# A change to a kernel

A Trainium2 kernel in raw Bass. Each change is traced through the code before it is run; then its result is given, and at the end why.

## The inputs

From the reference program:

~~~python
D_MODEL = 1024
BATCH = 1
SEQ = 512
DEPTH = 1
CHUNK = 64
N_META = 16
EPS = 1e-6
POOL_WIDTH = 512
POOL_GROUPS = 4
POOL_GROUP_DIM = POOL_WIDTH // POOL_GROUPS
POOL_WINDOWS = (2, 4, 8, 16)
GLA_HEADS = 4
GLA_DK = 64
GLA_DV = 128
GLA_KEY = GLA_HEADS * GLA_DK
GLA_VAL = GLA_HEADS * GLA_DV
GLA_GATE_RANK = 16
GLA_TAU = 16.0
D_FF = 4 * D_MODEL
IN_SIZES = (POOL_WIDTH, GLA_KEY, GLA_KEY, GLA_VAL, GLA_VAL, GLA_GATE_RANK, D_MODEL, D_MODEL)
N_IN = sum(IN_SIZES)
IN_SPLITS = [int(s) for s in np.cumsum(IN_SIZES)[:-1]]
MEM_LEN = 256
D_MIX = D_MODEL
D_RWKV = D_MIX // 2
D_CONV = D_MIX - D_RWKV
RWKV_HEAD = 64
RWKV_HEADS = D_RWKV // RWKV_HEAD
CONV_WIDTH = 31
DECAY_LORA = 64
AAA_LORA = 64
MV_LORA = 32
GATE_LORA = 128
XA_HEADS = 4
XA_HEAD_DIM = D_MODEL // XA_HEADS
D_FF_2 = -(-8 * D_MODEL // (3 * 256)) * 256
RMS_EPS = 1e-6
LN_EPS = 1e-5
GN_EPS = 64e-5
DECAY_SCALE = math.exp(-0.5)
N_RWKV_COLS = 3 * D_RWKV + DECAY_LORA + AAA_LORA + GATE_LORA
def setup_inputs(seed=0):
    out = dict(first_inputs(seed))
    for name, value in second_inputs(seed + 1).items():
        if name != "x":
            out[name + "_2"] = value
    return out
def setup_inputs(seed=0):
    import zlib
    import numpy as np
    out = dict(_drawn_inputs(seed))
    spreads = {}
    factors = {'b_gate': 3.307, 'gla_norm': 2.672, 'conv_ln_b_2': 4.667, 'k_k_2': 5.777, 'lnx_b_2': 5.768}
    for name, (base, spread) in spreads.items():
        noise = np.random.default_rng([zlib.crc32(name.encode()), seed]).standard_normal(out[name].shape)
        drawn = base * np.exp(spread * noise) if base else spread * noise
        out[name] = __import__('jax').numpy.asarray(drawn.astype(out[name].dtype))
    for name, factor in factors.items():
        out[name] = (out[name] * factor).astype(out[name].dtype)
    return out
~~~

## The kernel

This version passes the check below. Parts that the changes do not touch are left out, as marked.

~~~python
import concourse.bass as bass
from concourse import mybir
from contextlib import ExitStack
import math
P = 128
UNIT = 2048
DECAY = math.exp(-0.5)
CSH = 26
LAST = {1: 30, 2: 30, 3: 30 - CSH}
PFIRST = 3
TURNS_2 = """
aaaallaaasasxaxxXaXaaxXxXsxxxXnnnnXsXXlnsyyyyYnnYnyYnnnnnnYYnnnnsnnyyyYlYnlYnnnnnnsnnlnnsnnnnwtnltttwt
# ... lines 13 to 17 left out
c.ggccp.ch.hphcgpg.cghcp.cg.p.gc.hpgmggcpcph.cpphgpc.gpchp.ppimhmipmchciicfgimipimpfcmcccmcggmipfifp
# ... lines 19 to 48 left out
def unit_list():
# ... lines 50 to 52 left out
    def pair(tag, w, c0, n, nk=8, r0=0):
        for i in range(n):
            t(tag, w, r0, nk, (c0 + 256 * i, c0 + 256 * i + 128))
# ... lines 56 to 98 left out
    def up(self, sem, key, by=1):
        self.total[sem] = self.total.get(sem, 0) + by
        self.value[key] = (sem, self.total[sem])
        return self.handle(sem), by
# ... lines 103 to 108 left out
class Dry:
# ... lines 110 to 112 left out
    tensor_tensor_scan = tensor_reduce = copy_predicated = tensor_copy = memset = reciprocal = op
    dma_start = then_inc = wait_ge = op
class Eng:
    def __init__(self, raw, letter, book, value):
        self.raw, self.letter, self.book, self.value, self.seen = raw, letter, book, value, {}
    def wait_ge(self, *keys):
        for key in keys:
# ... lines 120 to 122 left out
            if n > self.seen.get(sem, 0):
                self.seen[sem] = n
                self.raw.wait_ge(self.book.handle(sem), n)
    def up(self, *key):
        stage = key[1] if key[0] == "mm" else key[0]
        return self.book.up(self.letter + "_" + stage.split(".")[0], key)
    def landed(self, sem, *key):
        return self.book.up("d_" + sem, key, 16)
    def mm(self, out_, l, x, start=True, stop=True):
        return self.raw.matmul(out_, l, x, start=start, stop=stop)
    def tr(self, out_, in_, idn):
        return self.raw.transpose(out_, in_, idn)
    def act(self, out_, in_, fn, scale=1.0, bias=0.0):
        return self.raw.activation(out_, in_, fn, bias=bias, scale=scale)
    def cp(self, out_, in_, scale=1.0):
        return self.raw.activation(out_, in_, mybir.ActivationFunctionType.Copy, scale=scale)
    def tt(self, out_, a, b, o):
        return self.raw.tensor_tensor(out_, a, b, o)
    def ts(self, out_, a, s1, o1, s2=None, o2=None):
        if o2 is None:
            return self.raw.tensor_scalar(out_, a, s1, None, o1)
        return self.raw.tensor_scalar(out_, a, s1, s2, o1, o2)
    def stt(self, out_, a, s, b, o1, o2):
        return self.raw.scalar_tensor_tensor(out=out_, in0=a, scalar=s, in1=b, op0=o1, op1=o2)
    def dma(self, dst, src):
        return self.raw.dma_start(dst, src)
class Plan:
    def __init__(self):
        self.steps, self.bank, self.before = [], {}, {}
# ... lines 152 to 273 left out
def schedule():
# ... lines 275 to 281 left out
    def bg_gla():
# ... lines 283 to 297 left out
        for lv in range(7):
# ... lines 299 to 309 left out
            for tp in range(2):
                for par in range(2):
                    pl.take("M", "gla.sc", lv, 2 * tp + par)
                put("gla.score", lv, tp)
                for par in range(2):
                    pl.rel("M", "gla.sc", lv, 2 * tp + par)
# ... lines 316 to 387 left out
        K = ("t.a" if h else "t.a_m", 2 + j)
# ... lines 389 to 571 left out
    def bg_prep():
        for hp in range(4):
# ... lines 574 to 587 left out
            put("prep.kk", hp)
# ... lines 589 to 973 left out
def program(nc, wstream, vecs, cf, cu, xT, metaT, memT, pmix, gup, wau, gupg, out, x2s, kvs):
# ... lines 975 to 979 left out
    with ctx:
        def sb(name, shape, dt=f32):
            return ctx.enter_context(nc.sbuf_tensor(name, shape, dt))
        raw = [sb(f"raw{i}", [P, UNIT]) for i in range(2)]
# ... lines 984 to 1036 left out
        def mask4(name):
            return mask(name).unsqueeze(1).to_broadcast([P, 4, 128])
# ... lines 1039 to 1046 left out
        def v4(x):
            return x.rearrange("p (a b) -> p a b", b=128)
        def c64(x):
            return x.rearrange("p (a b) -> p a b", b=64)
        def ps(*key):
            return banks[pl.bank[key]]
# ... lines 1053 to 1096 left out
        SC = [F(62 + z) for z in range(4)]
# ... lines 1098 to 1112 left out
        def mem_hl(k):
            ks = slice((k % 2) * 256, (k % 2) * 256 + 256)
            return R(4 + k // 2)[:, ks], R(k // 2)[:, ks]
        def mem2_hl(k):
            ks = slice((k % 2) * 256, (k % 2) * 256 + 256)
# ... lines 1118 to 1144 left out
        CHUNKS = [(a, slice(64 * par, 64 * par + 64), slice(128 * a + 64 * par, 128 * a + 64 * par + 64),
                   slice(64 * a, 64 * a + 64)) for a in range(4) for par in range(2)]
        sg, at, TC, TD, kkv, kp, Pp, nB = F(38), F(39), F(65), F(66), F(67), F(69), F(0), F(1)
        Y1, M2, ND, SS = F(8), F(9), F(19), F(20)
        STAT = {
# ... lines 1150 to 1245 left out
        def tensor(e):
            def dense(n, j, b, k, x, N, done=None, c0=0):
                _, _, _, nk, _, w, _ = UNITS[n]
                b = b[0:w, c0:c0 + N]
# ... lines 1250 to 1258 left out
            def mm(n, j, i, half):
                tag, nk = UNITS[n][0], UNITS[n][3]
                K = ("t." + tag, i)
                if half == 0:
                    e.wait_ge(freed(*K))
                for k in range(nk // 2) if half == 0 else range(nk // 2, nk):
                    dense(n, j, ps(*K), k, operand(tag, i, k), 256 if tag == "km" else 512, K)
# ... lines 1266 to 1291 left out
                xh, xl = xw(k)
                parts_ = ((WH, xh, [("w.hi", n, c), ("in.xh", k), ("in.msh",)]), (WH, xl, [("in.x", k), ("in.ms",)]),
                          (WL, xh, [("w.lo", n, c)]))
                for i, (w, x, keys) in enumerate(parts_):
                    e.wait_ge(*keys)
                    for j in range(2):
                        for h in range(2):
                            K = ("t." + UNITS[n][0] + ("" if h else "_m"), i0 + j)
                            if k == 0 and i == 0:
                                e.wait_ge(freed(*K))
                            a = (2 * k + j) * 128
                            t = e.mm(ps(*K)[:, 0:264], w[n % 2][:, a:a + 128], x[:, 264 * h:264 * h + 264],
                                     start=(k == 0 and i == 0), stop=(k == 7 and i == 2))
                            if k == 7 and i == 2:
                                t.then_inc(*e.up("mm", *K))
            def kt(n, j, i, k):
                K = ("t." + UNITS[n][0], i)
                if k == 0:
                    e.wait_ge(freed(*K))
                dense(n, j, ps(*K), k, operand(UNITS[n][0], i, k), 512, K)
            def ko(n, i0, k):
                tag = UNITS[n][0]
                for j in range(2):
                    K = ("t." + tag, i0 + j)
                    if k == 0:
                        e.wait_ge(freed(*K))
                    dense(n, j, ps(*K), k, operand(tag, i0 + j, k), 256 if tag == "km" else 512, K)
            def rows(n, i, name, k0=0, k1=8):
                K = ("t." + UNITS[n][0], n, i)
                b = ps(*K)
                w = 16 if name == "m" else 128
                t0 = 0 if name == "m" else 128 * i
                if k0 == 0:
                    e.wait_ge(freed(*K))
                for k in range(k0, k1):
                    rh, rl = WH[n % 2][:, k * 256:k * 256 + 256], WL[n % 2][:, k * 256:k * 256 + 256]
                    if name == "m":
                        xh, xl = [x[:, 0:16] for x in xw(k)]
                        key = ("in.ms",)
                    else:
                        xh, xl, key = operand(UNITS[n][0], i, k)
                        xh, xl = xh[:, t0:t0 + w], xl[:, t0:t0 + w]
                    e.wait_ge(("w.lo", n, k // 4), key)
                    e.mm(b[0:w, 0:256], xh, rh, start=(k == 0), stop=False)
                    e.mm(b[0:w, 0:256], xh, rl, start=False, stop=False)
                    t = e.mm(b[0:w, 0:256], xl, rh, start=False, stop=(k == 7))
                if k1 == 8:
                    t.then_inc(*e.up("mm", *K))
            def cols(s):
                acc, tmps, _, rows_, m, _, _, _ = STAT[s]
                b = ps(s + ".c")
                e.wait_ge(freed(s + ".c"), acc_end(s), ("in.cf",))
                for i in range(nt_of(s)):
                    c = slice(i * 128, i * 128 + rows_)
                    t = e.mm(b[0:rows_, i:i + 1], acc[:, c], mat(m)[:, 0:1], stop=s not in LATE)
                    if s in LATE:
                        e.wait_ge((s + ".sq", 7))
                        t = e.mm(b[0:rows_, i:i + 1], tmps[7 % len(tmps)][:, c], mat(m)[:, 0:1], start=False)
                t.then_inc(*e.up("mm", s + ".c"))
            def spread(s):
                n = STAT[s][3]
                b, o = ps(s + ".s"), tn_of(s)
                e.wait_ge(freed(s + ".s"), (s + ".rt",))
                for i in range(nt_of(s)):
                    t = e.mm(b[:, i * 128:i * 128 + n], o[:, i:i + 1].to_broadcast([n, 128]), ident[0:n, 0:n])
                t.then_inc(*e.up("mm", s + ".s"))
            def idle(m):
                e.wait_ge(freed("idle"))
                for i in range(m):
                    e.mm(ps("idle")[:, 0:256], WH[0][:, 0:128], half(R(32), 0))
            def gla_gate(i, h):
                n0, n1, _, _ = gate_parts(i, h)
                e.wait_ge(freed("gla.g", i, h), ("t.lr", 0), ("t.lr_m", 0), ("in.gu",))
                e.mm(ps("gla.g", i, h)[:, 0:n1 - n0], gup_sb[:, i * 128:(i + 1) * 128],
                     lrs[:, n0:n1]).then_inc(*e.up("mm", "gla.g", i, h))
            def gla_score(lv, tp):
                kk = [F(57 + i) if lv < 6 else k_ap(i)[:, 16:528] for i in range(2)]
                qq = [F(51 + i) if lv < 6 else F(27 + i) for i in range(2)]
                for par in range(2):
                    e.wait_ge(freed("gla.sc", lv, 2 * tp + par))
# ... lines 1372 to 1384 stand in the diff
                for tt in range(4):
                    t = e.tr(b[:, tt * 128:(tt + 1) * 128], F(57 + i)[:, tt * 128:(tt + 1) * 128], ident)
                t.then_inc(*e.up("mm", "gla.kt", i))
            def gla_turnm(i):
                e.wait_ge(freed("gla.kmt", i), ("gla.km", i))
                e.tr(ps("gla.kmt", i)[0:16, 0:128], sm[:, 32 + 16 * i:48 + 16 * i],
                     ident).then_inc(*e.up("mm", "gla.kmt", i))
            def gla_state0():
                b = ps("gla.s", 0)
                vn = pl.base["v"]
                e.wait_ge(freed("gla.s", 0), ("gla.kmt", 1), ("t.v", vn[1], 4))
                for i in range(2):
                    for hh in range(2):
                        h = 2 * i + hh
                        t = e.mm(b[hh * 64:hh * 64 + 64, i * 128:(i + 1) * 128], khm[:, h * 64:h * 64 + 64],
                                 vmeta[:, h * 128:(h + 1) * 128])
                t.then_inc(*e.up("mm", "gla.s", 0))
            def gla_state(c):
                b, s0 = ps("gla.s", c + 1), 64 * (c % 2)
                e.wait_ge(freed("gla.s", c + 1))
                for i in range(2):
                    for hh in range(2):
                        h = 2 * i + hh
                        t = e.mm(b[hh * 64:hh * 64 + 64, i * 128:(i + 1) * 128],
                                 F(59 + i)[s0:s0 + 64, (c // 2) * 128 + hh * 64:(c // 2) * 128 + hh * 64 + 64],
                                 F(29 + c // 2)[s0:s0 + 64, h * 128:(h + 1) * 128])
                t.then_inc(*e.up("mm", "gla.s", c + 1))
            def gla_out(i):
                for hh in range(2):
                    e.wait_ge(freed("gla.o", 2 * i + hh))
                e.wait_ge(("gla.sc", 6, 3), ("gla.s", 7), ("gla.s", 0), ("gla.qh", 1))
                for tt in range(4):
                    cs = slice(tt * 128, (tt + 1) * 128)
                    for hh in range(2):
                        h = 2 * i + hh
                        e.mm(ps("gla.o", h)[:, cs], F(29 + tt)[:, h * 128:(h + 1) * 128],
                             SC[2 * (tt // 2) + hh][:, (2 * (tt % 2) + i) * 128:(2 * (tt % 2) + i + 1) * 128], stop=False)
                    for c in (2 * tt, 2 * tt + 1):
                        cs = slice(c * 64, (c + 1) * 64)
                        for hh in range(2):
                            rows_ = slice(hh * 64, hh * 64 + 64)
                            t = e.mm(ps("gla.o", 2 * i + hh)[:, cs], S(c, i)[rows_, :], F(51 + i)[rows_, cs], start=False,
                                     stop=(c % 2 == 1))
                            if c == 7:
                                t.then_inc(*e.up("mm", "gla.o", 2 * i + hh))
            def mix(g):
                e.wait_ge(freed("in.mx", g), ("in.pool", g), ("in.pm",))
                e.mm(ps("in.mx", g)[:, :], pmx[:, g * 128:(g + 1) * 128], F(43 + g)).then_inc(*e.up("mm", "in.mx", g))
            def conv_mean():
                b = ps("conv.mean")
                e.wait_ge(freed("conv.mean"), ("conv.g", 0, 30), ("conv.acc", 1), ("conv.acc", 2), ("conv.j",))
                for i in range(4):
                    t = e.mm(b[:, :], mat("ones512"), CO[i], start=(i == 0), stop=(i == 3))
                t.then_inc(*e.up("mm", "conv.mean"))
            def prep_gates(hp):
                hs = slice(hp * 128, (hp + 1) * 128)
                e.wait_ge(freed("prep.w", hp), p_key(12), ("prep.wau",))
                e.mm(ps("prep.w", hp)[:, :], wau_sb[0:64, hs], F(36)[0:64, :]).then_inc(*e.up("mm", "prep.w", hp))
                e.wait_ge(freed("prep.a", hp))
                e.mm(ps("prep.a", hp)[:, :], wau_sb[64:128, hs], F(36)[64:128, :]).then_inc(*e.up("mm", "prep.a", hp))
            def halves(b, src, two):
                for tt in range(4):
                    t = e.mm(b[:, 2 * tt:2 * tt + 2], src[:, tt * 128:(tt + 1) * 128], two)
                return t
            def per_head(b, cols_):
                for tt in range(4):
                    for hh in range(2):
                        t = e.mm(b[64 * hh:64 * hh + 64, tt * 128:(tt + 1) * 128],
                                 cols_[:, 2 * tt + hh:2 * tt + hh + 1].to_broadcast([P, 64]), ident)
                return t
            def turn(b, src):
                for tt in range(4):
                    cs = slice(tt * 128, (tt + 1) * 128)
                    t = e.tr(b[:, cs], src[:, cs], ident)
                return t
            def prep_norm(hp):
                e.wait_ge(freed("prep.n", hp), ("prep.q2", hp))
                halves(ps("prep.n", hp), TC, blk2).then_inc(*e.up("mm", "prep.n", hp))
            def prep_kn(hp):
                e.wait_ge(freed("prep.kn", hp), ("prep.pw", hp))
                per_head(ps("prep.kn", hp), tn[:, 36:44]).then_inc(*e.up("mm", "prep.kn", hp))
# ... lines 1466 to 1469 left out
                turn(ps("prep.vt", hp), F(VS[hp])).then_inc(*e.up("mm", "prep.vt", hp))
            def prep_turn(hp, c):
                e.wait_ge(freed("prep.t", hp, c), ("prep." + ("nB", "K", "P")[c], hp))
                turn(ps("prep.t", hp, c), (nB, F(KS[hp]), Pp)[c]).then_inc(*e.up("mm", "prep.t", hp, c))
            HALVES = (slice(0, 64), slice(64, 128))
# ... lines 1475 to 1477 left out
            def prod(what, lhs, rhs, hp):
# ... lines 1479 to 1481 left out
                for _, rows_, cs, bl in CHUNKS:
                    t = [e.mm(ps(K, hp, hh)[rows_, bl], lhs[hs, cs], rhs[hs, cs]) for hh, hs in enumerate(HALVES)]
                    if bl.stop == 256 and rows_.stop == 128:
# ... lines 1485 to 1495 left out
            def head_tz(hp, lv):
# ... lines 1497 to 1499 left out
                for a, rows_, _, bl in CHUNKS:
                    h = rows_.start // 64
                    t = [e.mm(ps(K, hp, hh, lv)[HALVES[h ^ hh], bl], head_bufs(hp, hh)[2][rows_, bl],
                              ident[rows_, rows_]) for hh in range(2)]
                    if (a, h) == (3, 1):
                        done2(t, K, hp, lv)
            def head_x(hp, lv):
# ... lines 1507 to 1509 left out
                for a, rows_, _, bl in CHUNKS:
                    h = rows_.start // 64
                    t = [e.mm(parts(ps(K, hp, hh, lv)[HALVES[h ^ hh], 32 * a:32 * a + 32], lv),
                              head_bufs(hp, hh)[1][rows_, bl],
                              later(head_bufs(hp, hh)[2][rows_, bl], lv)) for hh in range(2)]
                    if (a, h) == (3, 1):
                        done2(t, K, hp, lv)
            def head_z(hp, lv):
# ... lines 1518 to 1520 left out
                for a, rows_, _, bl in CHUNKS:
                    h = rows_.start // 64
                    t = [e.mm(ps(K, hp, hh, lv)[rows_, 32 * a:32 * a + 32], head_bufs(hp, hh)[3][HALVES[h ^ hh], bl],
# ... lines 1524 to 1526 left out
            def head_px(hp, hh):
# ... lines 1528 to 1530 left out
                for a, rows_, _, bl in CHUNKS:
                    t = e.mm(b[rows_, bl], PK[rows_, bl], Vt[rows_, a * 128 + s0:a * 128 + s0 + 64])
                t.then_inc(*e.up("mm", "head.px", hp, hh))
            def head_gh(hp, hh):
                s0 = 64 * hh
                _, _, Z, _, PX, _, _, _ = head_bufs(hp, hh)
                b, Pt = ps("head.gh", hp, hh), prep_bufs(hp)[3]
                e.wait_ge(freed("head.gh", hp, hh), ("head.z", hp, hh, 5), ("head.px", hp, hh))
                for a, rows_, _, bl in CHUNKS:
                    t = e.mm(b[rows_, a * 128:a * 128 + 64], Z[rows_, bl], Pt[rows_, a * 128 + s0:a * 128 + s0 + 64])
                for a, rows_, _, bl in CHUNKS:
                    t = e.mm(b[rows_, a * 128 + 64:a * 128 + 128], Z[rows_, bl], PX[rows_, bl])
                t.then_inc(*e.up("mm", "head.gh", hp, hh))
            def fin_y1(hp):
# ... lines 1545 to 1548 left out
                for a, rows_, _, bl in CHUNKS:
                    for hh in range(2):
                        _, _, _, _, _, _, QT, GH = head_bufs(hp, hh)
                        t = e.mm(ps("fin.y1", hp, rows_.start // 64)[64 * hh:64 * hh + 64, bl],
                                 GH[rows_, a * 128:a * 128 + 64], QT[rows_, bl])
# ... lines 1554 to 1565 left out
            def fin_n(hp):
# ... lines 1567 to 1569 left out
                for a in range(4):
                    now = [(par, hh) for a_, par, hh in STATE if a_ == a]
                    for par, hh in now:
                        kc = slice(a * 128 + 64 * hh, a * 128 + 64 * hh + 64)
                        e.mm(ps("fin.n", hp, par)[HALVES[hh], a * 64:(a + 1) * 64], Kt[HALVES[par], kc],
                             Vt[HALVES[par], kc], stop=False)
                    for par, hh in now:
                        kc = slice(a * 128 + 64 * hh, a * 128 + 64 * hh + 64)
# ... lines 1578 to 1589 left out
            def fin_yc(hp):
# ... lines 1591 to 1595 left out
                two = [(slice(64 * hh, 64 * hh + 64), *head_bufs(hp, hh)[5:8]) for hh in range(2)]
                for a, rows_, _, bl in CHUNKS:
                    o = ps("fin.yc", hp, rows_.start // 64)
                    for hs, RT, _, _ in two:
                        e.mm(o[hs, bl], Vt[rows_, a * 128 + hs.start:a * 128 + hs.stop], RT[rows_, bl], stop=False)
                    for hs, _, QT, GH in two:
                        t = e.mm(o[hs, bl], GH[rows_, a * 128 + 64:a * 128 + 128], QT[rows_, bl], start=False)
                t.then_inc(*e.up("mm", "fin.yc", hp))
            def fin_y(hp):
                b = ps("fin.y", hp)
                e.wait_ge(freed("fin.y", hp), ("fin.s", hp, 6), ("fin.y1", hp))
                for _, _, cs, _ in CHUNKS:
                    for hh in range(2):
                        hs = slice(64 * hh, 64 * hh + 64)
                        t = e.mm(b[hs, cs], SS[hs, cs], Y1[hs, cs])
# ... lines 1611 to 1616 left out
                halves(ps("fin.var", hp), ND, blk2).then_inc(*e.up("mm", "fin.var", hp))
            def fin_rs(hp):
                e.wait_ge(freed("fin.rs", hp), ("fin.pw", hp))
                per_head(ps("fin.rs", hp), tn[:, 44:52]).then_inc(*e.up("mm", "fin.rs", hp))
# ... lines 1621 to 1655 left out
        def scalar(e):
# ... lines 1657 to 1662 left out
            def piece(n, c):
                a, b = cut_list(n)[c]
                e.wait_ge(("w.in", n, c))
                e.cp(WH[n % 2][:, a:b], raw[n % 2][:, a:b]).then_inc(*e.up("w.hi", n, c))
            def split(n):
                for c, (a, b) in enumerate(cut_list(n)):
                    e.wait_ge(("w.in", n), used(n - 2))
                    e.cp(WH[n % 2][:, a:b], raw[n % 2][:, a:b]).then_inc(*e.up("w.hi", n, c))
# ... lines 1671 to 1908 left out
            def att_score(h, tt):
                c = 16 * (h % 2) + 4 * tt
                e.wait_ge(("att.mx", h, tt), ("mm", "t.wb", 7))
                e.raw.activation(pr_ap(h, tt), ps("att.s", h, tt)[:, 0:256], ACT.Exp, bias=sm[:, c:c + 1], scale=1.0,
# ... lines 1913 to 1950 left out
            run(e, {
# ... lines 1952 to 1957 left out
                "prep.decay": prep_decay, "prep.kk": prep_kk, "prep.v": prep_v, "prep.scale": prep_scale, "prep.shift": prep_shift,
# ... lines 1959 to 1964 left out
        def vector(e):
# ... lines 1966 to 1971 left out
            def split(n):
                for c, (a, b) in enumerate(cut_list(n)):
                    lo(("w.lo", n, c), WL[n % 2][:, a:b], raw[n % 2][:, a:b], WH[n % 2][:, a:b], "w.hi", n, c)
# ... lines 1975 to 1977 left out
            def piece(n, c):
                a, b = cut_list(n)[c]
                lo(("w.lo", n, c), WL[n % 2][:, a:b], raw[n % 2][:, a:b], WH[n % 2][:, a:b], "w.hi", n, c)
# ... lines 1981 to 1986 left out
                lo(("in.ms",), x_meta(1), mg, x_meta(0), "in.msh")
            def sq_in(k):
                if k:
                    acc, tmps = STAT["in.rs"][0], STAT["in.rs"][1]
                    e.wait_ge(("in.rs.sq", k), ("in.rs.acc", k - 1) if k > 1 else ("in.rs.sq", 0))
                    e.tt(acc, acc, tmps[k % len(tmps)], ADD).then_inc(*e.up("in.rs.acc", k))
            def sum_im():
                e.wait_ge(("in.msq",))
                e.raw.tensor_reduce(msq[:, :], mg2.rearrange("p k t -> p t k"), mybir.AxisListType.X,
                                    ADD).then_inc(*e.up("in.mq"))
            def cols(s):
                e.wait_ge(("mm", s + ".c"))
                e.ts(tn_of(s), ps(s + ".c")[0:STAT[s][3], 0:nt_of(s)], STAT[s][6], ADD).then_inc(*e.up(s + ".c"))
            def normed(tag, i, dst, rows_=P):
                b0, b1 = ps("t." + tag + "_m", i), ps("t." + tag, i)
                e.wait_ge(("mm", "t." + tag + "_m", i), ("in.rm.s",))
                e.tt(dst[:, 0:16], b0[0:rows_, 0:16], mrs[0:rows_, :], MUL)
                e.wait_ge(("in.rs.s",))
                e.tt(dst[:, 16:264], b0[0:rows_, 16:264], RSTD[0:rows_, 0:248], MUL).then_inc(*e.up("t." + tag + "_m", i))
                e.wait_ge(("mm", "t." + tag, i))
                e.tt(dst[:, 264:528], b1[0:rows_, 0:264], RSTD[0:rows_, 248:512], MUL).then_inc(*e.up("t." + tag, i))
            def ev_a(i):
                normed("a", i, a_ap(i))
            def ev_k(i):
                normed("k", i, k_ap(i))
            def ev_lr(i):
                normed("lr", i, lrs, 16)
            def ev_q(i):
                e.wait_ge(("mm", "t.q", i))
                e.stt(F(27 + i), ps("t.q", i)[:, :], 0.125, RSTD, MUL, MUL).then_inc(*e.up("t.q", i))
            def ev_v(n, i):
                uu = n - pl.base["v"][0]
                e.wait_ge(("mm", "t.v", n, i), ("in.rm.rt",) if i == 4 else ("in.rs.rt",))
                dst, m, s = (vmeta, 16, rcm) if i == 4 else (F(29 + i), P, rc4[:, i:i + 1])
                e.ts(dst[:, 256 * uu:256 * uu + 256], ps("t.v", n, i)[0:m, 0:256], s, MUL).then_inc(*e.up("t.v", n, i))
            def cu_():
                e.wait_ge(("in.cu",))
                e.raw.tensor_copy(U[:, :], cu_raw).then_inc(*e.up("in.U"))
            def pool(g):
                src = cur = a_ap(g)
                width = 1
                for s in range(g + 1):
                    n0 = 2 * width - 1
                    dst = F(47, 528) if s % 2 == 0 else F(47, 1056)[:, 528:1056]
                    if s == 0:
                        e.wait_ge(("t.a", g), ("t.a_m", g), ("in.pool", g - 1) if g else None)
                    else:
                        e.wait_ge(("in.pl", g, s - 1))
                    e.tt(dst[:, n0:528], cur[:, n0:528], cur[:, n0 - width:528 - width], ADD).then_inc(*e.up("in.pl", g, s))
                    cur, width = dst, 2 * width
                e.wait_ge(("in.pl", g, g))
                e.stt(F(43 + g), cur[:, 16:528], 1.0 / width, src[:, 16:528], MUL, SUB).then_inc(*e.up("in.pool", g))
            def gla_gate(i, h):
                n0, n1, _, yy = gate_parts(i, h)
                e.wait_ge(("gla.ab", i, h))
                e.ts(yy, ps("gla.g", i, h)[:, 0:n1 - n0], vec("b_gate", i), ADD, s2=0.0,
                     o2=MIN).then_inc(*e.up("gla.g", i, h))
            def gla_scan(i):
                for h in range(2):
                    n0, n1, xx, yy = gate_parts(i, h)
                    e.wait_ge(("gla.ln", i, h), ("gla.g", i, h))
                    e.tt(b_ap(i)[:, n0:n1], yy, xx, SUB).then_inc(*e.up("gla.bb", i, h))
                e.wait_ge(("gla.bb", i, 1), ("in.U",))
                e.raw.tensor_tensor_scan(bs(i), RS528, b_ap(i), 0.0, MUL, ADD).then_inc(*e.up("gla.b", i))
            def gla_zero():
                e.wait_ge(("gla.b", 1))
                for z in range(4):
                    e.raw.memset(SC[z], 0.0).then_inc(*e.up("gla.sc", -1, z))
            def gla_exp(lv, i):
                m = 32 >> lv
                v3 = bs(i, 16, 528).rearrange("p (a b) -> p a b", b=2 * m)
                ref = v3[:, :, m - 1:m].to_broadcast([P, 256 // m, 2 * m])
                d3 = Dm[i].rearrange("p (a b) -> p a b", b=2 * m)
                e.wait_ge(("gla.b", i))
                if lv:
                    e.wait_ge(("gla.fk", lv - 1, i), ("gla.fq", lv - 1, i))
                e.tt(d3, v3, ref, SUB).then_inc(*e.up("gla.d", lv, i))
            def gla_prod(lv, i):
                e.wait_ge(("gla.e", lv, i), ("t.q", i), ("mm", "gla.sc", lv - 1, 3) if lv else None)
                e.tt(F(51 + i), Dm[i], F(27 + i), MUL).then_inc(*e.up("gla.fq", lv, i))
# ... lines 2067 to 2074 stand in the diff
                sk = sm[:, 32 + 16 * i:48 + 16 * i]
                e.wait_ge(("gla.eb", i), ("mm", "gla.sc", 6, 3))
                e.tt(F(51 + i), Dm[i], F(27 + i), MUL).then_inc(*e.up("gla.qh", i))
                e.wait_ge(("gla.qh", i))
                e.tt(d3, v3, v3[:, :, 63:64].to_broadcast([P, 8, 64]), SUB).then_inc(*e.up("gla.dk", i))
                e.tt(sk, bs(i, 0, 16), bs(i, 15, 16).to_broadcast([P, 16]), SUB).then_inc(*e.up("gla.dm", i))
                e.wait_ge(("gla.ek", i))
                e.tt(F(57 + i), Dm[i], k_ap(i)[:, 16:528], MUL).then_inc(*e.up("gla.kh", i))
                e.wait_ge(("gla.em", i))
                e.tt(sk, sk, k_ap(i)[:, 0:16], MUL).then_inc(*e.up("gla.km", i))
            def gla_state(c):
                b = ps("gla.s", c + 1)
                e.wait_ge(("mm", "gla.s", c + 1), ("gla.s", c), ("gla.sa", c) if c else None, ("gla.se", 1))
                for i in range(2):
                    e.stt(S(c + 1, i), S(c, i), sm[:, 8 * i + c:8 * i + c + 1], b[:, i * 128:(i + 1) * 128],
                          MUL, ADD).then_inc(*e.up("gla.s" if i else "gla.sa", c + 1))
            def gla_norm(h):
                e.wait_ge((f"gla.n{h}.s",))
                e.stt(F(OS[h]), F(OS[h]), vec("gla_norm", h), F(60), MUL, MUL).then_inc(*e.up("gla.y", h))
            def mix(g):
                lo_scaled(("in.mx", g), R(39 + g), ps("in.mx", g)[:, :], vec("pool_scale", g), R(34 + g), "in.mxh", g)
            def ev_r(i):
                e.wait_ge(("mm", "t.r", i), ("mm", "t.po", 7))
                e.tt(F(34 + i), ps("t.r", i)[:, :], RSTD, MUL).then_inc(*e.up("t.r", i))
            def ev_ga(i):
                e.wait_ge(("mm", "t.ga", i), ("in.ya", i - 2) if i >= 2 else None)
                e.tt((TMP, TMP2)[i % 2], ps("t.ga", i)[:, :], RSTD, MUL).then_inc(*e.up("t.ga", i))
            def ev_gb(i):
                e.wait_ge(("mm", "t.gb", i), ("in.x", 7))
                e.tt(F(i), ps("t.gb", i)[:, :], RSTD, MUL).then_inc(*e.up("t.gb", i))
            def og(h):
                e.wait_ge(("gla.y", h), ("in.r", h))
                e.tt(F(OS[h]), F(OS[h]), F(34 + h), MUL).then_inc(*e.up("in.og", h))
                lo(("in.os", h), R(29 + h), F(OS[h]), R(62 + h), "in.oh", h)
            def ev_go(i):
                e.wait_ge(("mm", "t.go", i), ("in.gb", i))
                e.tt(F(i), ps("t.go", i)[:, :], F(i), MUL).then_inc(*e.up("t.go", i))
            def go_lo(i):
                lo(("in.m", i), R(16 + i), F(i), R(8 + i), "in.mh2", i)
            def ev_wo(i):
                e.wait_ge(("mm", "t.wo", i), ("in.xd2", i))
                e.tt(F(i), F(i), ps("t.wo", i)[:, :], ADD).then_inc(*e.up("t.wo", i))
                lo_scaled(("ffn.u", i), R(32 + i), F(i), vec("norm_ffn", i), R(24 + i), "ffn.uh", i)
            def gfg_():
                c = vcol("norm_final")
                g = vcol("norm_gains_2")
                e.tt(gfg, V[:, c:c + 8], V[:, g:g + 8], MUL).then_inc(*e.up("ffn.gfg"))
            def ev_f1(i):
                e.wait_ge(("mm", "t.f1", i), ("ffn.rs.s",), ("ffn.h", i - 2) if i >= 2 else None)
                e.stt(F(56 + i % 2), ps("t.f1", i)[:, :], 0.0, RSTD, MAX, MUL).then_inc(*e.up("t.f1", i))
            def ev_f2(i):
                q = i % 8
                if i < 8:
                    e.wait_ge(("ffn.rs.sq", q), ("ffn.u", q))
                else:
                    e.wait_ge(("t.f2", i - 8))
                e.wait_ge(("mm", "t.f2", i))
                e.tt(F(q), F(q), ps("t.f2", i)[:, :], ADD).then_inc(*e.up("t.f2", i))
                if i >= 24:
                    lo_scaled(("mid.x", q), R(16 + q), F(q), gfg[:, q:q + 1], R(8 + q), "mid.xh", q)
            def midb():
                cA, cB = tn_of("mid.a"), tn_of("mid.b")
                e.wait_ge(("mid.a.rt",), ("mid.b.c",))
                e.tt(cB, cB, cA, MUL).then_inc(*e.up("mid.b0"))
                e.wait_ge(("mid.b0",))
                e.tt(cB, cB, cA, MUL).then_inc(*e.up("mid.b1"))
                e.wait_ge(("mid.b1",))
                e.ts(cB, cB, 1e-6, ADD).then_inc(*e.up("mid.b2"))
                e.wait_ge(("mid.b3",))
                e.tt(cB, cB, cA, MUL).then_inc(*e.up("mid.b.rt"))
            def cvz():
                e.wait_ge(("mm", "t.f2", 31))
                for i in range(4):
                    e.raw.memset(ZC[i][:, 0:30], 0.0).then_inc(*e.up("mid.z", i))
            def ev_cv(idx):
                i, j = idx // 2, idx % 2
                e.wait_ge(("mm", "t.cv", idx), ("mid.b.s",))
                if j == 0:
                    e.stt(ZC[i][:, 30:542], ps("t.cv", idx)[:, :], 0.5, RSTD, MUL, MUL).then_inc(*e.up("t.cv", idx))
                    return
# ... lines 2155 to 2208 left out
            def prep_scan(hp):
                e.wait_ge(("prep.sg", hp), ("in.U",), ("prep.P", hp - 1) if hp else ("mm", "mid.b.c"))
                e.raw.tensor_tensor_scan(TC, RS512, sg, 0.0, MUL, ADD).then_inc(*e.up("prep.tb", hp))
# ... lines 2212 to 2253 left out
            def head_a(hp, hh):
                K = ("head.a", hp, hh)
                e.wait_ge(("mm", *K), ("head.zi", hp, hh))
                e.raw.copy_predicated(c64(head_bufs(hp, hh)[2]), half4("u0"), c64(ps(*K)[:, 0:256])).then_inc(*e.up(*K))
# ... lines 2258 to 2290 left out
            def fin_s0(hp):
                e.wait_ge(("mm", "fin.y", hp - 1) if hp else None)
                e.raw.memset(SS[:, 0:64], 0.0).then_inc(*e.up("fin.s00", hp))
                e.wait_ge(("fin.n", hp, 0))
                e.raw.tensor_copy(SS[:, 64:128], ND[:, 0:64]).then_inc(*e.up("fin.s", hp, 0))
# ... lines 2296 to 2360 left out
            def att_score(h, tt):
# ... lines 2362 to 2364 left out
                e.raw.tensor_reduce(nm, ps("att.s", h, tt)[:, 0:256], mybir.AxisListType.X, MAX,
                                    negate=True).then_inc(*e.up("att.mx", h, tt))
                e.wait_ge(("att.s", h, tt))
                e.raw.reciprocal(ss, ss).then_inc(*e.up("att.rc", h, tt))
# ... lines 2369 to 2412 left out
        def gpsimd(e):
# ... lines 2414 to 2424 left out
            def gla_prod(lv, i):
                e.wait_ge(("gla.e", lv, i), ("t.k", i),
                          ("mm", "gla.sc", lv - 1, 3) if lv else ("gla.b", 1))
# ... lines 2428 to 2510 left out
        def sync(e):
            def load(n):
# ... lines 2513 to 2516 left out
                e.dma(raw[n % 2][:, 0:sz],
                      wstream[o:o + P * sz].rearrange("(p n) -> p n", n=sz)).then_inc(*e.landed(f"w{n % 2}", "w.in", n))
            def pro():
# ... lines 2520 to 2522 left out
                def piece(c):
                    a, b = cut_list(0)[c]
                    e.dma(raw[0][:, a:b], w0[:, a:b]).then_inc(*e.landed(f"w0{c}", "w.in", 0, c))
# ... lines 2526 to 2683 left out
~~~

## The check

Each version is built for the chip and then run in the instruction-level simulator with its race detector on. The run must end, and the outputs must be finite and agree with the reference within bounds. A version can fail by a data race, a semaphore race, a deadlock, NaN or inf, wrong values, a read of memory that it has not written, or a refusal by the build. The simulator fills memory that was never written with NaN and refuses most reads of bytes that still belong to an earlier tile.

## Change 1, to the kernel above

~~~diff
--- before.py
+++ after.py
@@ -1372,13 +1372,16 @@
                 if lv < 6:
                     e.wait_ge(("gla.fk", lv, 1), ("gla.fq", lv, 1))
                 for tl in range(2):
-                    cs = slice((2 * tp + tl) * 128, (2 * tp + tl + 1) * 128)
                     for i in range(2):
-                        for par in range(2):
-                            K, rows_ = ("gla.sc", lv, 2 * tp + par), slice(64 * par, 64 * par + 64)
-                            t = e.mm(ps(*K)[:, (2 * tl + i) * 128:(2 * tl + i + 1) * 128], kk[i][rows_, cs], qq[i][rows_, cs])
-                            if (tl, i) == (1, 1):
-                                t.then_inc(*e.up("mm", *K))
+                        for ch in range(2):
+                            c0 = (2 * tp + tl) * 128 + 64 * ch
+                            o0 = (2 * tl + i) * 128 + 64 * ch
+                            for par in range(2):
+                                K, rows_ = ("gla.sc", lv, 2 * tp + par), slice(64 * par, 64 * par + 64)
+                                t = e.mm(ps(*K)[64 * ch:64 * ch + 64, o0:o0 + 64], kk[i][rows_, c0:c0 + 64],
+                                         qq[i][rows_, c0:c0 + 64])
+                                if (tl, i, ch) == (1, 1, 1):
+                                    t.then_inc(*e.up("mm", *K))
             def gla_turn(i):
                 b = ps("gla.kt", i)
                 e.wait_ge(freed("gla.kt", i), ("gla.kh", i))
@@ -2067,8 +2070,11 @@
             def gla_score(lv, tp):
                 for z in (2 * tp, 2 * tp + 1):
                     e.wait_ge(("mm", "gla.sc", lv, z), ("gla.sc", lv - 1, z))
-                    e.raw.copy_predicated(v4(SC[z]), mask4(f"g{lv}"),
-                                          v4(ps("gla.sc", lv, z)[:, :])).then_inc(*e.up("gla.sc", lv, z))
+                    for ch in range(2):
+                        c = slice(64 * ch, 64 * ch + 64)
+                        t = e.raw.copy_predicated(v4(SC[z])[c, :, c], mask4(f"g{lv}")[c, :, c],
+                                                  v4(ps("gla.sc", lv, z)[:, :])[c, :, c])
+                    t.then_inc(*e.up("gla.sc", lv, z))
             def gla_ends(i):
                 v3 = bs(i, 16, 528).rearrange("p (a b) -> p a b", b=64)
                 d3 = Dm[i].rearrange("p (a b) -> p a b", b=64)
~~~

### Trace

1. The diff, hunk by hunk.
 - Tensor `gla_score`: each [128,128] product per (tl, i, par) becomes two [64,64] products, ch = 0 and 1. They land on partitions 64·ch, columns `o0:o0+64`, of bank ("gla.sc", lv, 2*tp+par). The increment condition becomes (tl, i, ch) == (1, 1, 1).
 - Vector `gla_score`: one `copy_predicated` over [128,4,128] becomes two over [64,4,64], sliced `[c, :, c]` on SC[z], the mask and the bank. One increment sits on the second.
 - No buffer, bank, tag or key is added.

2. Do the products compute the same numbers where they overlap? The old one for tp=0, tl=0, i=0, par=0 took `kk[0][0:64, 0:128]` and `qq[0][0:64, 0:128]` into columns 0:128. Entry (s, t) is the dot product of key token s and query token t.
 - New, ch=0: c0=0, o0=0, tokens 0:64 of both, into partitions 0:64, columns 0:64.
 - New, ch=1: c0=64, o0=64, tokens 64:128, into partitions 64:128, columns 64:128.
 - Middle trip tp=0, tl=1, i=0, ch=1: c0=192, o0=320. The old block started at column 256 with tokens 128:256, so the local offset is 64 on both axes.
 - Last trip tp=1, tl=1, i=1, ch=1: c0=448, o0=448; c0+64=512 is the end of the 512 tokens and o0+64=512 the end of the bank.
 The two diagonal blocks of each 128-square carry the former values.

3. Operand legality on TensorE. `kk` and `qq` both start at partition 64·par, so the row tile is 0 or 64. The output starts at partition 64·ch, so the column tile is 0 or 64, with M=64 and N=64. `prod` already issues this form: `e.mm(ps(K, hp, hh)[rows_, bl], lhs[hs, cs], rhs[hs, cs])`, where rows and halves take 0 and 64. The Trainium skill on TensorE requires the tile position to follow the operands' start partitions, and here it does.

4. Can concurrent tiles collide in a PSUM bank? Issue order is ch0/par0, ch0/par1, ch1/par0, ch1/par1. The Trainium skill on PSUM warns that two row tiles must not write one bank at once, while different column tiles may. The bank index 2*tp+par changes with the row tile, so each bank is written from one row tile only. ch0 and ch1 share a bank but use separate column tiles and partitions. No collision arises.

5. Accumulation flags. `def mm(self, out_, l, x, start=True, stop=True)` starts every product afresh. A start clears bits for the bank × the quadrants written, not data. No product adds to an earlier one, so a later clear costs nothing. ch=0 covers quadrants 0 and 1, and ch=1 quadrants 2 and 3, both whole.

6. Does the semaphore still mean that the bank is complete? For par=0 the increment rides on (1,1,1), the last of 8 products in that bank (tl × i × ch), and likewise for par=1. The page on TensorE states that MATMULs start and complete in program order, so the other seven have landed. Each key is raised exactly once, as before, so the totals in `Book.up` do not move. The `freed` waits at the head of the par loop stay; so do the waits on ("gla.fk", lv, 1) and ("gla.fq", lv, 1) for lv < 6.

7. The off-diagonal quarters of the bank are now unwritten. Does anything read them? The `copy_predicated` reads `v4(ps(...))[c, :, c]`: partitions 64·ch.. and, in each of four 128-column blocks, columns 64·ch..64·ch+64. The written set is block 2*tl+i in 0..3 with that same inner offset. For ch=1 the reads start at columns 64, 192, 320 and 448; the writes of ch=1 have o0 = 64, 192 (tl=0) and 320, 448 (tl=1). The sets match exactly, so NaN in unwritten PSUM is not touched.

8. `gla_out` reads all of SC, `SC[2 * (tt // 2) + hh][:, ...]`, 128 rows by 128 columns. Who writes its off-diagonal quarters? `e.raw.memset(SC[z], 0.0)` in `gla_zero` fills each tile, and the level-0 copy waits on ("gla.sc", -1, z). So they are zero, provided that the masks never selected them before.

9. Did any mask g0..g6 select cross-chunk pairs? The mask data itself is left out. The decomposition fixes it: `m = 32 >> lv` with blocks of 2m, hence at most 64 tokens; level 6 uses the undecayed pair for single tokens. Pairs from an earlier 64-chunk enter through `S(c, i)` for c = 2*tt and 2*tt+1 separately, and `gla_state` builds one state per 64 tokens. A cross-chunk mask entry would count those pairs twice and give wrong values in the passing version. The dropped quarters were therefore masked out.

10. VectorE operands of the split copy. Output, mask and PSUM data all start at partition 0 for ch=0 and 64 for ch=1, so no pair of inputs lies in different quadrants. One tensor input is in PSUM, which is allowed. The mask view is `unsqueeze(1).to_broadcast([P, 4, 128])`; slicing `[c, :, c]` leaves the zero-step middle dimension whole and gives [64,4,64], as do the other two operands. Partitions still come from dim 0 alone.

11. The ch=0 copy carries no increment. Is its write ordered for readers? VectorE's queue is strict FIFO, and the increment is on the copy after it. `normed` already does this: its write of `dst[:, 0:16]` has no increment and is covered by the next instruction's "t.…_m". The two copies write disjoint partitions, so neither depends on the other. At the next level the wait on ("gla.sc", lv - 1, z) precedes both. On the release side, the bank's reuse still hangs on the later copy of the two.

12. The writers of `kk` and `qq` for level lv+1 wait on ("mm", "gla.sc", lv, 3), raised by the last product of tp=1, par=1, which is the final product of the level. All earlier reads precede it on TensorE.

13. Weighing: no fault found in ordering, coverage, legality or values. The riskiest new access is the vector read of a partly written bank, closed by `v4(ps("gla.sc", lv, z)[:, :])[c, :, c]` matching `ps(*K)[64 * ch:64 * ch + 64, o0:o0 + 64]`. A small doubt remains over the unprinted masks. The forecast is that the version passes.

Verdict before the run: it passes the check (chance of passing: 93 in 100).

### Result

The version passed the check. It also gave the right result on a Trainium2 chip.

## Why change 1 passed

A near version read memory that it had not written, or went out of bounds:

~~~text
RuntimeError: Attempt to read data for psum tensor ps5 (id: 6) accessed memory that's partially uninitialized
~~~

From that version to this one:

~~~diff
--- before.py
+++ after.py
@@ -2071,6 +2071,9 @@
                 for z in (2 * tp, 2 * tp + 1):
                     e.wait_ge(("mm", "gla.sc", lv, z), ("gla.sc", lv - 1, z))
-                    e.raw.copy_predicated(v4(SC[z]), mask4(f"g{lv}"),
-                                          v4(ps("gla.sc", lv, z)[:, :])).then_inc(*e.up("gla.sc", lv, z))
+                    for ch in range(2):
+                        c = slice(64 * ch, 64 * ch + 64)
+                        t = e.raw.copy_predicated(v4(SC[z])[c, :, c], mask4(f"g{lv}")[c, :, c],
+                                                  v4(ps("gla.sc", lv, z)[:, :])[c, :, c])
+                    t.then_inc(*e.up("gla.sc", lv, z))
             def gla_ends(i):
                 v3 = bs(i, 16, 528).rearrange("p (a b) -> p a b", b=64)
~~~

The change leaves two 64 by 64 quarters of each 128-column block of the bank unwritten: `t = e.mm(ps(*K)[64 * ch:64 * ch + 64, o0:o0 + 64]` fills only the 64 partitions from 64·ch and the 64 columns from o0, with o0 = 0, 128, 256, 384 for ch=0 and 64, 192, 320, 448 for ch=1. The easiest break is a reader that still takes the whole bank. The near version kept `v4(ps("gla.sc", lv, z)[:, :])` as the data of one `copy_predicated`. The simulator stopped with "psum tensor ps5 ... partially uninitialized"; the message names no instruction, but the lines that differ from the passing version are only this copy, so it is the reader. A mask of zeros does not spare the read.

The passing version slices output, mask and data with `[c, :, c]`, which is exactly the written set. The rule, that data never written may as a rule not be read even under a mask, comes from the message together with the lines that differ. Before the change the matmuls filled all 128 partitions and 512 columns, so the full read was safe. The unwritten quarters of SC are still defined: `e.raw.memset(SC[z], 0.0)` fills them before level 0, and `gla_out` reads those zeros. Ordering holds because the single increment sits on the last product per bank, and MATMULs complete in program order by the Trainium skill on TensorE.

The trace in hindsight. The forecast was right, and step 7 decided it: it asked whether the unwritten quarters are read and matched the starts 64, 192, 320, 448 of reads and writes, which recount correctly. Step 8 supplied the other half, the memset. Step 9 rested on mask data that is left out and inferred it from `m = 32 >> lv` and the 64-token states; the correct outputs, in the simulator and on the chip, settle that no needed pair was dropped.

To carry over. When matmuls are narrowed to part of a PSUM bank, compare the written rectangles with every read of that bank, predicated copies included, since a mask does not excuse the read, and check who defines the skipped part of the destination.
